# A change to a kernel

A Trainium2 kernel in raw Bass. Each change is traced through the code before it is run; then its result is given, and at the end why.

## The inputs

From the reference program:

~~~python
D_MODEL = 1024
BATCH = 1
SEQ = 512
DEPTH = 1
D_CONV = D_MODEL
CONV_A_WIDTH = 31
D_RNN = 1536
N_RNN_HEADS = 16
RNN_HEAD_DIM = D_RNN // N_RNN_HEADS
CONV_B_WIDTH = 4
LRU_C = 8.0
D_FF = 4 * D_MODEL
EPS = 1e-6
SPLITS = (D_CONV, D_CONV, D_RNN, D_RNN, D_MODEL, D_MODEL)
D_IN = sum(SPLITS)
DEPTH_2 = 2
N_A_LAYERS = DEPTH_2 // 2
N_B_LAYERS = DEPTH_2 - N_A_LAYERS
HGRN_EXPAND = 128
HGRN_HEADS = D_MODEL // HGRN_EXPAND
HGRN_DK = HGRN_EXPAND
HGRN_DV = D_MODEL // HGRN_HEADS
HGRN_CHUNK = 64
MLA_HEADS = 16
MLA_NOPE = 128
MLA_ROPE = 64
MLA_V = 128
MLA_Q_LORA = 256
MLA_KV_LORA = 256
ROPE_THETA = 10000.0
QBLOCK = 128
D_FF_2 = 4 * D_MODEL
_drawn_inputs = setup_inputs
def setup_inputs(seed=0):
    out = dict(first_inputs(seed))
    for name, value in second_inputs(seed + 1).items():
        if name != "x":
            out[name + "_2"] = value
    return out
def setup_inputs(seed=0):
    import zlib
    import numpy as np
    out = dict(_drawn_inputs(seed))
    spreads = {}
    factors = {'g_mix': 4.281,
     'conv_a_b': 2.858,
     'ln_g': 5.279,
     'ln_b': 6.024,
     'b_rg_a': 8.0,
     'b_rg_x': 8.0,
     'g_mlp': 2.754,
     'hgrn_norm_2': 3.411,
     'hgrn_g_norm_2': 4.615,
     'mla_norm_2': 8.0,
     'mla_q_norm_2': 8.0,
     'kv_in_norm_2': 8.0,
     'kv_norm_2': 8.0,
     'final_norm_2': 8.806,
     'mlp_norm_2': 3.877}
    for name, (base, spread) in spreads.items():
        noise = np.random.default_rng([zlib.crc32(name.encode()), seed]).standard_normal(out[name].shape)
        drawn = base * np.exp(spread * noise) if base else spread * noise
        out[name] = __import__('jax').numpy.asarray(drawn.astype(out[name].dtype))
    for name, factor in factors.items():
        out[name] = (out[name] * factor).astype(out[name].dtype)
    return out
~~~

## The kernel

This version passes the check below. Parts that the changes do not touch are left out, as marked.

~~~python
from contextlib import ExitStack
import numpy as np
import concourse.bass as bass
from concourse import mybir
P = 128
T = 512
TB = T // P
D = 1024
KD = D // P
D_RNN = 1536
RT = D_RNN // P
TAPS_A = 31
# ... lines 13 to 20 left out
LEVELS = (64, 32, 16, 8, 4, 2, 1)
X_BANKS = (2, 3, 4, 5, 6, 7, 2, 3)
Y_BANKS = (4, 5, 6, 0, 1, 2, 3, 4)
LN_EXP = "natural_log_exp_and_others"
# ... lines 25 to 43 left out
N_COLUMNS = _at
# ... lines 45 to 68 left out
def build_program(nc, a, out):
    ctx = ExitStack()
    with ctx:
        top = [nc.sbuf_base + (-nc.sbuf_base) % 32]
        def place(name, shape, dt, at=None):
# ... lines 74 to 78 left out
        def sem(name):
            return ctx.enter_context(nc.semaphore(name))
        raw, _ = place("raw", [P, 2, 2048], F32)
        w_hi, _ = place("w_hi", [P, 2, 2048], F32R)
        w_lo, _ = place("w_lo", [P, 2, 2048], F32R)
        vec, _ = place("vec", [P, N_COLUMNS], F32)
        ident, _ = place("ident", [P, P], F32)
        ones, _ = place("ones", [P, P], F32)
        small, _ = place("small", [P, 128], F32)
        tmp, a_tmp = place("tmp", [P, 4, T], F32)
        rst, a_rst = place("rst", [P, 2, T], F32)
        X, _ = place("X", [P, KD, T], F32)
        XH, a_xh = place("XH", [P, KD, T], F32R)
        XL, _ = place("XL", [P, KD, T], F32R)
        S = top[0]
        TILE = T * 4
        x_tm, _ = place("x_tm", [P, TB, D], F32, S)
        CO, _ = place("CO", [P, KD, T], F32, S)
        MH, _ = place("MH", [P, KD, T], F32R, S)
        V, _ = place("V", [P, RT, T], F32, S + 8 * TILE)
        VGH, _ = place("VGH", [P, RT, T], F32R, S + 8 * TILE)
        G, _ = place("G", [P, RT, T], F32, S + 20 * TILE)
        VGL, _ = place("VGL", [P, RT, T], F32R, S + 20 * TILE)
        XBR_MORE = RT * 4 * 4
        XBR, _ = place("XBR", [P, RT, 4 + T], F32, S + 20 * TILE)
        SBG, _ = place("SBG", [P, KD, T], F32, S + 32 * TILE + XBR_MORE)
        ML, _ = place("ML", [P, KD, T], F32R, S + 32 * TILE + XBR_MORE)
        XHU, _ = place("XHU", [P, KD, T], F32R, S + 8 * TILE)
        XLU, _ = place("XLU", [P, KD, T], F32R, S + 32 * TILE + XBR_MORE)
        GA, _ = place("GA", [P, KD, T], F32, S + 40 * TILE + XBR_MORE)
        M, _ = place("M", [P, KD, T], F32, S + 40 * TILE + XBR_MORE)
        PAD = TAPS_A - 1
        UP, _ = place("UP", [P, 2, PAD + T], F32, a_tmp)
        VH, _ = place("VH", [P, 3, T], F32R, S + 32 * TILE + XBR_MORE)
        VL, _ = place("VL", [P, 3, T], F32R, S + 35 * TILE + XBR_MORE)
# ... lines 114 to 118 left out
        FH, _ = place("FH", [P, KD, T], F32R, S)
        FL, _ = place("FL", [P, KD, T], F32R, S + KD * TILE)
        base = S
        OH, _ = place("OH", [P, KD, T], F32R, base)
        OL, _ = place("OL", [P, KD, T], F32R, base + 8 * TILE)
# ... lines 124 to 139 left out
        AH, _ = place("AH", [P, HEADS_M, T], F32R, a_xh)
        AL, _ = place("AL", [P, HEADS_M, T], F32R, S)
        base = S + 16 * TILE
        KN, _ = place("KN", [P, 4, T], F32, base)
        QN, _ = place("QN", [P, 4, T], F32, base + 4 * TILE)
        VT, _ = place("VT", [P, TB, 512], F32, base + 8 * TILE)
        TRIANGLE = TB * (TB + 1) // 2 * P
        PM, _ = place("PM", [P, 2, TRIANGLE], F32, base + 12 * TILE)
        PT, _ = place("PT", [P, TRIANGLE], F32, base + 17 * TILE)
        QR, _ = place("QR", [P, 4, T], F32, base + 20 * TILE)
        KR, _ = place("KR", [P, T], F32, base + 24 * TILE)
        KR_ODD, _ = place("KR_ODD", [P, T], F32, a_rst + TILE)
# ... lines 152 to 155 left out
        CKH, _ = place("CKH", [P, 2, T], F32R, base + 28 * TILE)
        CKL, _ = place("CKL", [P, 2, T], F32R, base + 30 * TILE)
        CQH, _ = place("CQH", [P, 2, T], F32R, a_tmp)
        CQL, _ = place("CQL", [P, 2, T], F32R, a_tmp + 2 * TILE)
        CQ, _ = place("CQ", [P, 8, T], F32, S + 8 * TILE)
        CK, _ = place("CK", [P, 8, T], F32, S)
# ... lines 162 to 166 left out
        ps = ctx.enter_context(nc.psum_tensor("ps", [P, 8, T], F32))
        raw_in = [sem("raw_in_0"), sem("raw_in_1")]
        hi_done = sem("hi_done")
        lo_done = sem("lo_done")
        halves = sem("halves")
        parts_in = sem("parts_in")
# ... lines 173 to 178 stand in the diff
            if name not in S_:
                S_[name] = sem(name)
# ... lines 181 to 188 stand in the diff
        }
        def att(name, value):
            return s_(taken_over[name][0]), value + taken_over[name][1]
        kinds = {
            "norm": ["n_mix"],
            "scaled": ["n_mlp0", "n_hg", "n_mlp1", "n_mla", "n_kv", "n_mlp2"],
            "small": ["cq", "ckv"],
            "mlp": ["mlp0", "mlp1", "mlp2"],
            "sum": ["wo", "hwo", "mwo"],
        }
        kind_of = {n: kind for kind, stages in kinds.items() for n in stages}
        def signals(n, what):
            if kind_of[n] == "norm":
                return {"sq": TB, "mean": 1, "ln": 1, "inv": 1}.get(what, KD)
            if kind_of[n] == "scaled":
                if what in ("hi", "lo"):
                    return KD
                return 0 if n in ("n_hg", "n_mla") else {"sq": KD, "add": KD - 1, "mean": 1, "ln": 1, "inv": 1}[what]
            if kind_of[n] == "small":
                return 1 if what in ("mean", "ln", "inv") else 2
            return {"mlp": {"t": 4 + 32, "sq": 32, "fh": 32, "fl": 4 + 32, "dn": 4 + 32}, "sum": {"x": 4 + KD}}[kind_of[n]][what]
        def sig(n, what):
            return s_(kind_of[n] + "_" + what)
        def at(n, what, value):
            stages = kinds[kind_of[n]]
            return sig(n, what), value + sum(signals(m, what) for m in stages[:stages.index(n)])
        def half_at(c, j=1):
            return 2 * c + (5 + j)
        def col(name, k=0, n=1):
            return vec[:, COLUMN[name] + k:COLUMN[name] + k + n]
# ... lines 219 to 244 left out
        def norm_dve(dve, n, gain, between):
            for k in range(KD + 1):
                if k == 4:
                    between()
                if k < KD:
                    if k >= 2:
                        dve.wait_ge(*at(n, "lo", k - 1))
                    dve.scalar_tensor_tensor(tmp[:, 2 + k % 2], X[:, k], col(gain, k), rst[:, 1], ALU.mult, ALU.mult)\
                        .then_inc(sig(n, "t"), 1)
                if k >= 1:
                    dve.wait_ge(*at(n, "hi", k))
                    dve.tensor_tensor(XL[:, k - 1], tmp[:, 2 + (k - 1) % 2], XH[:, k - 1].bitcast(F32),
                                      ALU.subtract).then_inc(sig(n, "lo"), 1)
        def scaled_act(act, n, k, ready, gain, off=0, xh=XH):
            act.wait_ge(*ready)
            act.activation(xh[:, k], X[:, k], ACT.Copy, scale=col(gain, off + k)).then_inc(sig(n, "hi"), 1)
        def square_act(act, n, k):
            if k >= 4:
                act.wait_ge(*at(n, "add", k - 4 + (k == 4)))
            act.activation(tmp[:, k % 4], X[:, k], ACT.Square).then_inc(sig(n, "sq"), 1)
# ... lines 265 to 268 left out
        def scaled_dve(dve, n, k, gain, off=0, xh=XH, xl=XL):
            dve.wait_ge(*at(n, "hi", k + 1))
            dve.scalar_tensor_tensor(xl[:, k], X[:, k], col(gain, off + k), xh[:, k].bitcast(F32), ALU.mult,
                                     ALU.subtract).then_inc(sig(n, "lo"), 1)
        def square_dve(dve, n, k):
# ... lines 274 to 278 left out
            dve.tensor_tensor(rst[:, 0], rst[:, 0] if k >= 2 else tmp[:, 0], tmp[:, k % 4], ALU.add)\
                .then_inc(sig(n, "add"), 1)
        def squares_pe(pe, n):
            pe.wait_ge(*at(n, "add", KD - 1))
            pe.matmul(ps[:, 7], ones[:], rst[:, 0], start=True, stop=True).then_inc(sig(n, "mean"), 1)
        block = ctx.enter_context(nc.Block())
# ... lines 285 to 294 stand in the diff
                if not waited:
                    slot_free(c)
                v = raw[:, s].rearrange("p (k n) -> p k n", k=8)
                for h in range(2):
                    sp.dma_start(v[:, 4 * h:4 * h + 4],
                                 w[bass.ds(row0 + 512 * h, 512), bass.ds(col0, 256)]
                                 .rearrange("(k p) n -> p k n", p=P)).then_inc(raw_in[s], 16)
            def load1(c, s, w, col0, kt):
                slot_free(c)
                v = raw[:, s, 0:kt * P].rearrange("p (k n) -> p k n", k=kt)
                for h in range(2):
                    sp.dma_start(v[:, h * kt // 2:(h + 1) * kt // 2],
                                 w[h * kt * P // 2:(h + 1) * kt * P // 2, bass.ds(col0, P)]
                                 .rearrange("(k p) n -> p k n", p=P)).then_inc(raw_in[s], 16)
            w_in = a["w_in"]
            def load_band(c, s, i):
                slot_free(c)
                for h in range(2):
                    sp.dma_start(raw[:, s, h * 7 * P:(h + 1) * 7 * P], a["bands"][i][:, h * 7 * P:(h + 1) * 7 * P])\
# ... lines 314 to 321 stand in the diff
                if kind == "band":
                    load_band(c, c % 2, i)
                else:
                    load8(c, c % 2, w_in, Z_COLUMN[kind] + 256 * i)
            c = FIRST["bo"]
            with sp.Fori(0, 4) as i:
                for s in range(2):
                    load1(2 * i + c + s, s, a["w_b_out"], i * 256 + P * s, RT)
            sp.wait_ge(s_("lru_done"), 3 + RT)
            sp.dma_start(X[:], x_keep).then_inc(s_("x_back"), 16)
            c = FIRST["ya"]
            with sp.Fori(0, 2) as i:
                for s in range(2):
                    load8(2 * i + c + s, s, a["w_a_out"], i * 512 + 256 * s)
            c = FIRST["wo"]
            with sp.Fori(0, 2) as i:
# ... lines 338 to 349 left out
            with sp.Fori(0, HEADS_H) as h:
                for s, ws in enumerate((("hgrn_w_q_2", "hgrn_w_f_2"), ("hgrn_w_g_2", "hgrn_w_i_2"))):
                    slot_free(2 * h + c + s)
                    sp.sem_inc(s_("slot_seen"), 1)
                    v = raw[:, s].rearrange("p (k n) -> p k n", k=8)
                    for n, w in enumerate(ws):
                        sp.dma_start(v[:, :, n * P:(n + 1) * P],
                                     a[w][:, bass.ds(h * P, P)].rearrange("(k p) n -> p k n", p=P)).then_inc(raw_in[s], 16)
# ... lines 358 to 373 left out
            with sp.Fori(0, 4) as i:
# ... lines 375 to 381 left out
                sp.wait_ge(parts_in, i * 64 + 64)
                sp.sem_inc(raw_in[0], 32)
                slot_free(2 * i + c + 1)
                sp.sem_inc(s_("slot_seen"), 1)
                for h, w in enumerate(("kv_w_uk_2", "kv_w_uv_2")):
                    sp.dma_start(raw[:, 1, h * 1024:(h + 1) * 1024].rearrange("p (k n) -> p k n", k=2),
                                 a[w][:, bass.ds(i * 512, 512)].rearrange("(k p) n -> p k n", p=P))\
                        .then_inc(raw_in[1], 16)
# ... lines 390 to 396 left out
            for half in range(2):
                for b, (ready, n) in enumerate((("y_act", 1), ("y_dve", 1), ("y_act", 2), ("y_dve", 2))):
                    sp.wait_ge(s_(ready), 2 * half + n)
                    cols = slice(512 * half, 512 * half + 512)
                    sp.dma_start(out[0, b * P:(b + 1) * P, cols], y_tm[:, b, cols]).then_inc(out_done, 16)
            sp.wait_ge(out_done, 16 * 2 * TB)
        @block.gpsimd
        def _(pool):
            pool.sem_inc(lo_done, 2)
            def split_lo(c, s):
                pool.wait_ge(hi_done, c + 1)
                pool.tensor_tensor(w_lo[:, s], raw[:, s], w_hi[:, s].bitcast(F32), ALU.subtract)\
# ... lines 409 to 411 left out
                    split_lo(2 * i + s, s)
        @block.scalar
        def _(act):
            def split_hi(c, s):
# ... lines 416 to 442 stand in the diff
                + [(XBR[:, j, 4:4 + T], ACT.Identity, 2 * KD + j) for j in range(4)]
            def columns_scaled(ns):
                for n in ns:
                    dst, func, bias = SCALED[n]
                    act.wait_ge(s_("z_scaled"), n + 1)
                    act.activation(dst, dst, func, bias=col("b_in", bias)).then_inc(ev, 1)
            def scaled_hi(ks):
                for k in ks:
                    act.wait_ge(*at("n_mix", "t", k + 1))
                    act.activation(XH[:, k], tmp[:, 2 + k % 2], ACT.Copy).then_inc(sig("n_mix", "hi"), 1)
            split_hi(2, 0)
            columns_scaled((0, 1))
            scaled_hi(range(4))
            split_hi(3, 1)
# ... lines 457 to 463 left out
            def z_act(c, kind, i):
                dst, off, func, bias = KINDS[kind]
                if (kind, i) == ("gb", 0):
                    act.wait_ge(s_("v_done"), RT)
                if kind == "sa":
                    act.wait_ge(s_("u_done"), 2 * i + 2)
                for j in range(2):
                    t = 2 * i + j
                    act.wait_ge(halves, half_at(c, j))
# ... lines 473 to 476 left out
            def band_act(c, i):
# ... lines 478 to 480 left out
                act.wait_ge(halves, half_at(c, 0))
# ... lines 482 to 603 left out
            def gates_act(h, first=False):
                act.wait_ge(s_("h_f0"), h + 1)
                act.activation(HF[:], HF[:], ACT.Sigmoid).then_inc(s_("hf_sg"), 1)
                act.wait_ge(s_("hf_sg"), h + 1)
                act.activation(HF[:], HF[:], ACT.Identity, scale=small[:, bass.ds(h + 112, 1)],
                               bias=small[:, bass.ds(h + 88, 1)]).then_inc(s_("hf_f"), 1)
                if not first:
                    act.wait_ge(s_("h_g"), 8 * h - 7)
                    act.wait_ge(s_("h_qk"), 14 * h)
                act.wait_ge(s_("hf_f"), h + 1)
                act.activation(HK[:], HF[:], ACT.Identity, scale=-1.0, bias=ones[:, 0:1]).then_inc(s_("hk_done"), 1)
                act.wait_ge(s_("h_q0"), h + 1)
                act.activation(HQ[:], HZ[:], ACT.Silu).then_inc(s_("hq_done"), 1)
# ... lines 617 to 619 left out
            def decays_act(h, n, first=False):
# ... lines 621 to 624 left out
                act.activation(HEB[:, n], HF[:], ACT.Exp).then_inc(s_("h_eb"), 1)
                act.wait_ge(s_("h_kd_arg"), h + 1)
                act.activation(HKD[:, n], HKD[:, n], ACT.Exp).then_inc(s_("h_kd_e"), 1)
                if first:
                    split_hi(c + 3, 1)
                for l in range(len(LEVELS)):
                    act.wait_ge(s_("h_arg"), 14 * h + 2 * l + 2)
                    act.activation(HE[:, l], HE[:, l], ACT.Exp).then_inc(s_("h_e"), 1)
            def square_out(h):
                act.wait_ge(s_("h_o"), h + 1)
                act.activation(tmp[:, 0], ps[:, 6], ACT.Square).then_inc(s_("h_sq"), 1)
            def root_out(h):
                act.wait_ge(s_("h_mean"), h + 1)
                act.activation(rst[:, 0], ps[:, 7], ACT.Ln, bias=col("eps"), scale=1.0 / P).then_inc(s_("h_ms"), 1)
                act.wait_ge(s_("h_ms"), h + 2)
                act.activation(rst[:, 1], rst[:, 0], ACT.Exp, scale=-0.5).then_inc(s_("h_inv"), 1)
            def out_act(h):
                act.wait_ge(s_("h_t2"), h + 1)
                act.activation(OH[:, bass.ds(h, 1)], tmp[:, 1:2], ACT.Copy).then_inc(s_("oh_done"), 1)
            def head_act(h, n, more=True, first=False):
                if not first:
                    root_out(h - 1)
                if not first:
                    split_hi(2 * h + c + 3, 1)
                    out_act(h - 1)
                if more and not first:
                    split_hi(2 * h + c + 4, 0)
                act.wait_ge(s_("h_vt"), h + 1)
# ... lines 653 to 662 stand in the diff
                else:
                    act.preload_act_table_set(LN_EXP)
                    split_hi(2 * h + c + 4, 0)
                square_out(h)
            act.sem_inc(s_("h_ms"), 1)
            gates_act(0, first=True)
# ... lines 669 to 673 left out
            head_act(7, 1, more=False)
            root_out(7)
            out_act(7)
            split_hi(FIRST["hwo"] + 3, 1)
            sum_act("hwo", 4, "n_mlp1", "mlp_norm_2", begun=2)
            act.dma_start(cos_t[:], a["cos"]).then_inc(consts_in, 16)
            act.dma_start(sin_t[:], a["sin"]).then_inc(consts_in, 16)
            act.dma_start(swap_t[:], a["swap"]).then_inc(consts_in, 16)
            act.dma_start(neg_t[:], a["neg"]).then_inc(consts_in, 16)
# ... lines 683 to 693 left out
            def small_squares(n, W):
                for k in range(2):
                    act.wait_ge(*at(n, "c", k + 1))
                    act.activation(W[:, 4 + k], W[:, k], ACT.Square).then_inc(sig(n, "sq"), 1)
# ... lines 698 to 710 left out
            act.sem_inc(att("a_ptc", 0)[0], 2)
# ... lines 712 to 773 left out
            def after_mlp2(k):
# ... lines 775 to 777 left out
                act.activation(tmp[:, k % 4], X[:, k], ACT.Square).then_inc(s_("y_sq"), 1)
                act.activation(X[:, k], X[:, k], ACT.Copy, scale=col("final_norm_2", k)).then_inc(s_("y_gain"), 1)
            mlp_act("mlp2", after_mlp2)
            act.preload_act_table_set(LN_EXP)
            act.wait_ge(s_("y_mean"), 1)
            act.activation(small[:, 96:100], ps[:, 7, 0:TB], ACT.Ln, bias=col("eps"), scale=1.0 / D)\
                .then_inc(s_("y_inv"), 1)
            act.wait_ge(s_("y_inv"), 1)
            act.activation(small[:, 100:104], small[:, 96:100], ACT.Exp, scale=-0.5).then_inc(s_("y_inv"), 1)
            act.wait_ge(s_("y_inv"), 2)
            for n in range(0, 2 * TB, 2):
                act.wait_ge(s_("y_turned"), n + 1)
                act.activation(y_half(n), ps[:, Y_BANKS[n]], ACT.Copy, scale=small[:, 100 + n % TB:101 + n % TB])\
                    .then_inc(s_("y_act"), 1)
# ... lines 792 to 797 stand in the diff
            nl, ab, e, sm = small[:, 0:12], small[:, 12:24], small[:, 24:36], small[:, 36:48]
            zz, rr, ch = small[:, 48:60], small[:, 72:84], small[:, 60:72]
# ... lines 800 to 827 stand in the diff
            lc.wait()
            lc.put(dve.reciprocal(rr, sm))
            lc.wait()
            lc.put(dve.tensor_tensor(zz, e, rr, ALU.mult))
# ... lines 832 to 838 left out
            lc.wait()
            lc.put(dve.scalar_tensor_tensor(rr, rr, 1.0, zz, ALU.add, ALU.mult))
            lc.put(dve.tensor_scalar(nl, nl, 0.0, -4.0, ALU.max, ALU.mult))
            lc.wait()
# ... lines 843 to 848 stand in the diff
            SCALED = [CO[:, 0], CO[:, 1], GA[:, 0], GA[:, 1]] + [XBR[:, j, 4:4 + T] for j in range(4)]
            def columns_scaled(ns):
                for n in ns:
                    dve.wait_ge(halves, half_at(n // 2, n % 2))
                    dve.tensor_tensor(SCALED[n], ps[:, n % 4], rst[:, 1], ALU.mult).then_inc(s_("z_scaled"), 1)
            columns_scaled((0, 1))
            norm_dve(dve, "n_mix", "g_mix", lambda: columns_scaled((2, 3)))
            columns_scaled((4, 5))
            dve.wait_ge(*at("n_mix", "lo", KD))
            dve.memset(UP[:, :, 0:PAD], 0.0).then_inc(s_("pads"), 1)
            dve.wait_ge(s_("pads"), 2)
            cs = s_("conv")
            ev = s_("z_evac")
            def gated(i):
                for n in range(2):
                    t = 2 * i + n
                    dve.wait_ge(ev, evacuated("g", t))
                    dve.tensor_tensor(UP[:, n, PAD:PAD + T], CO[:, t], GA[:, t], ALU.mult).then_inc(s_("u_done"), 1)
            def conv_a(i, taps):
                base = i * (2 * TAPS_A + 2)
                for tap in taps:
                    for n in range(2):
# ... lines 871 to 875 left out
                        if tap == 0:
                            dve.wait_ge(s_("u_done"), t + 1)
                            dve.tensor_scalar(acc, src, w, col("conv_a_b", t), ALU.mult, ALU.add).then_inc(cs, 1)
# ... lines 879 to 913 left out
                    dve.tensor_scalar(VH[:, j], V[:, 3 * i + j], 1.0, None, ALU.mult).then_inc(s_("vh_done"), 1)
# ... lines 915 to 941 left out
                    dve.tensor_tensor(G[:, t], G[:, t], V[:, t], ALU.mult).then_inc(s_("vg_t"), 1)
                for j, t, n in tiles:
                    dve.wait_ge(s_("vg_t"), n)
                    dve.tensor_scalar(VGH[:, t], G[:, t], 1.0, None, ALU.mult).then_inc(s_("vg_hi"), 1)
# ... lines 946 to 978 left out
            for k in range(1, KD):
                if k >= 2:
                    dve.wait_ge(s_("mu_add"), k - 1)
                dve.tensor_tensor(rst[:, 0], rst[:, 0] if k >= 2 else CO[:, 0], CO[:, k], ALU.add)\
                    .then_inc(s_("mu_add"), 1)
            def out_b(ts):
                for t in ts:
                    dve.wait_ge(halves, half_at(FIRST["bo"] + t))
                    dve.wait_ge(ev, evacuated("sb", t))
                    dve.tensor_tensor(SBG[:, t], ps[:, (Z_TILES + t) % 4], SBG[:, t], ALU.mult).then_inc(s_("yb_evac"), 1)
            out_b(range(1))
            dve.wait_ge(s_("mu_done"), 1)
            for k in range(KD):
                dve.tensor_tensor(CO[:, k], CO[:, k], rst[:, 1], ALU.subtract).then_inc(s_("xc_done"), 1)
            out_b(range(1, 2))
            for k in range(1, KD):
                dve.wait_ge(s_("xc_sq"), k + 1)
                if k >= 2:
                    dve.wait_ge(s_("xc_add"), k - 1)
                dve.tensor_tensor(rst[:, 0], rst[:, 0] if k >= 2 else tmp[:, 0], tmp[:, k % 3], ALU.add)\
                    .then_inc(s_("xc_add"), 1)
            out_b(range(2, 4))
            dve.wait_ge(s_("ln_inv"), 2)
            for k in range(KD):
                dve.scalar_tensor_tensor(CO[:, k], CO[:, k], col("ln_g", k), rst[:, 1], ALU.mult, ALU.mult)\
                    .then_inc(s_("ln_y"), 1)
            out_b(range(4, 5))
            for k in range(KD):
# ... lines 1007 to 1012 stand in the diff
                    dve.wait_ge(ev, evacuated("sa", t))
                    dve.tensor_tensor(M[:, t], M[:, t], ps[:, 4 + t % 4], ALU.mult).then_inc(s_("ma_done"), 1)
                    dve.wait_ge(s_("ma_done"), t + 1)
                    dve.wait_ge(s_("yb_evac"), t + 1)
                    dve.tensor_tensor(M[:, t], M[:, t], SBG[:, t], ALU.add).then_inc(s_("m_done"), 1)
                for t in (2 * j, 2 * j + 1):
                    dve.wait_ge(s_("mh_done"), t + 1)
# ... lines 1020 to 1027 stand in the diff
                    else:
                        dve.wait_ge(halves, half_at(c + k // 2, k % 2) if per == 2 else half_at(c + k))
                    dve.tensor_tensor(X[:, k], X[:, k], ps[:, banks[k]], ALU.add).then_inc(xs, 1)
                    if k:
                        after(k - 1)
                    if k in (5, 7):
                        dve.wait_ge(*at(n, "x", k + 5))
                        dve.sem_inc(sig(m, "dn"), 2)
                after(KD - 1)
            def mlp_dve(n, after):
                c = FIRST[n]
                def up(q):
                    with dve.Fori(0, 2) as i:
                        for j in range(4):
                            f = 8 * q + 4 * i + j
                            t, t2 = tmp[:, j % 2:j % 2 + 1], tmp[:, 2 + j % 2:3 + j % 2]
                            dve.wait_ge(halves, half_at(8 * q + 2 * i + c + j // 2, j % 2))
                            dve.wait_ge(*at(n, "fl", f + 3))
                            dve.scalar_tensor_tensor(t, ps[:, j:j + 1], 0.0, rst[:, 1:2], ALU.max, ALU.mult)\
                                .then_inc(sig(n, "t"), 1)
                            dve.wait_ge(*at(n, "t", f + 5))
                            dve.tensor_tensor(t2, t, t, ALU.mult).then_inc(sig(n, "sq"), 1)
                            dve.wait_ge(*at(n, "sq", f + 1))
                            dve.wait_ge(*at(n, "fh", f + 1))
                            dve.tensor_tensor(FL[:, bass.ds(4 * i + j, 1)], t2, FH[:, bass.ds(4 * i + j, 1)].bitcast(F32),
                                              ALU.subtract).then_inc(sig(n, "fl"), 1)
                with dve.Fori(0, 3) as q:
                    up(q)
                    with dve.Fori(0, 2) as i:
                        for j in range(4):
                            dve.wait_ge(halves, half_at(8 * q + 2 * i + c + 4 + j // 2, j % 2))
                            dve.tensor_tensor(X[:, bass.ds(4 * i + j, 1)], X[:, bass.ds(4 * i + j, 1)], ps[:, j:j + 1],
                                              ALU.add).then_inc(sig(n, "dn"), 1)
                up(3)
                for k in range(KD):
                    dve.wait_ge(halves, half_at(c + 28 + k // 2, k % 2))
                    dve.tensor_tensor(X[:, k], X[:, k], ps[:, k % 4], ALU.add).then_inc(sig(n, "dn"), 1)
# ... lines 1065 to 1067 left out
            def sum_scaled(st, per, banks_free, n, gain, off=0, xh=XH, xl=XL, **how):
                m = n[2:]
                dve.sem_inc(sig(m, "fl"), 4)
                dve.sem_inc(sig(m, "t"), 4)
                def after(k):
                    scaled_dve(dve, n, k, gain, off, xh, xl)
                    square_dve(dve, n, k)
# ... lines 1075 to 1081 stand in the diff
                .then_inc(s_("f_gain"), 1)
            def after_mlp0(k):
                dve.wait_ge(*at("n_hg", "hi", k + 1))
                dve.scalar_tensor_tensor(XL[:, k], X[:, k], small[:, 48 + k:49 + k], XH[:, k].bitcast(F32), ALU.mult,
                                         ALU.subtract).then_inc(sig("n_hg", "lo"), 1)
                if k == 0:
                    return
                for n, acc in enumerate((HZ, HF)):
# ... lines 1090 to 1092 left out
                    dve.tensor_tensor(acc[:], acc[:] if k >= 2 else tmp[:, 2 * n], tmp[:, 2 * n + k % 2], ALU.add)\
# ... lines 1094 to 1097 left out
            dve.wait_ge(consts_in, 32 + 32)
# ... lines 1099 to 1106 left out
            dve.tensor_scalar(small[:, 112:120], small[:, 88:96], -1.0, 1.0, ALU.mult, ALU.add).then_inc(s_("h_ready"), 1)
# ... lines 1108 to 1112 left out
            dve.tensor_tensor(rst[:, 1], rst[:, 1], FR[:], ALU.mult).then_inc(s_("f_sums"), 1)
# ... lines 1114 to 1152 left out
            def to_end_dve(h, n):
                dve.wait_ge(s_("h_scan"), h + 1)
                b4 = HF[:].rearrange("p (c t) -> p c t", t=P)
                last = b4[:, :, P - 1:P].to_broadcast([P, TB, P])
                dve.tensor_tensor(HKD[:, n].rearrange("p (c t) -> p c t", t=P), last, b4, ALU.subtract)\
                    .then_inc(s_("h_kd_arg"), 1)
            def decays_dve(h, levels):
                for l in levels:
                    m = LEVELS[l]
# ... lines 1162 to 1164 left out
                    dve.tensor_tensor(ev[:, :, 0], ref, bv[:, :, 0], ALU.subtract).then_inc(s_("h_arg"), 1)
                    dve.tensor_tensor(ev[:, :, 1], bv[:, :, 1], ref, ALU.subtract).then_inc(s_("h_arg"), 1)
            def rest_dve(h, n):
                dve.wait_ge(halves, half_at(2 * h + c + 1, 1))
                dve.tensor_tensor(HVF[:], ps[:, 3], HR[:], ALU.mult).then_inc(s_("h_vf"), 1)
                dve.tensor_tensor(HGATE[:, n], ps[:, 2], HR[:], ALU.mult).then_inc(s_("h_g0"), 1)
# ... lines 1171 to 1185 stand in the diff
                dve.wait_ge(lo_done, FIRST["hwo"] + s + 3)
                for half, w in enumerate((w_hi, w_lo)):
                    dve.tensor_copy(XH[:, 6 + s, half * 256:half * 256 + 256], w[:, s, 7 * 256:8 * 256])\
                        .then_inc(s_("h_kept"), 1)
            def head_dve(h, n, more=True):
                if more:
                    gates_dve(h + 1)
                levels_dve(h, range(4))
                if more:
# ... lines 1195 to 1200 left out
                if more:
# ... lines 1202 to 1209 left out
                if more:
# ... lines 1211 to 1213 left out
                    decayed_dve(h + 1, 1 - n)
                dve.wait_ge(s_("h_inv"), h + 1)
                dve.scalar_tensor_tensor(tmp[:, 1], ps[:, 6], col("hgrn_g_norm_2"), rst[:, 1], ALU.mult, ALU.mult)\
# ... lines 1217 to 1219 left out
                dve.tensor_tensor(tmp[:, 1], tmp[:, 1], HGATE[:, n], ALU.mult).then_inc(s_("h_t2"), 1)
                dve.wait_ge(s_("oh_done"), h + 1)
                dve.tensor_tensor(OL[:, bass.ds(h, 1)], tmp[:, 1:2], OH[:, bass.ds(h, 1)].bitcast(F32), ALU.subtract)\
                    .then_inc(s_("ho_done"), 1)
                dve.scalar_tensor_tensor(X[:, bass.ds(h, 1)], X[:, bass.ds(h, 1)], dcol("g_final", h),
                                         FR[:].rearrange("p (a t) -> p a t", a=1), ALU.mult, ALU.mult)
            dve.sem_inc(s_("h_t1"), 1)
            gates_dve(0)
            floor_dve(0)
            scan_dve(0)
# ... lines 1230 to 1237 stand in the diff
            head_dve(6, 0)
            head_dve(7, 1, more=False)
            sum_scaled("hwo", 2, (s_("ho_done"), HEADS_H), "n_mlp1", "mlp_norm_2", banks=range(KD),
                       closed=lambda k: (s_("h_closed"), k + 1))
# ... lines 1242 to 1247 left out
            dve.wait_ge(*at("n_kv", "inv", 1))
            c = FIRST["kvq"]
            def small_copy(n, W, bank, ready):
                for k in range(2):
                    dve.wait_ge(halves, ready[k])
                    dve.tensor_tensor(W[:, k], ps[:, bank + k], rst[:, 1], ALU.mult).then_inc(sig(n, "c"), 1)
            def small_norm_dve(n, W, gain, hi, lo):
                dve.wait_ge(*at(n, "inv", 1))
                for k in range(2):
                    dve.scalar_tensor_tensor(W[:, 2 + k], W[:, k], col(gain, k), W[:, 6], ALU.mult, ALU.mult)\
                        .then_inc(sig(n, "t"), 1)
                for k in range(2):
                    dve.wait_ge(*at(n, "hi", k + 1))
                    dve.tensor_tensor(lo[:, k], W[:, 2 + k], hi[:, k].bitcast(F32), ALU.subtract).then_inc(sig(n, "lo"), 1)
# ... lines 1262 to 1264 left out
            dve.wait_ge(halves, half_at(c + 3))
            dve.tensor_tensor(QR[:, 2], ps[:, 2], rst[:, 1], ALU.mult).then_inc(s_("kr_raw"), 1)
            dve.wait_ge(consts_in, 32 + 32 + 64)
# ... lines 1268 to 1283 left out
            dve.sem_inc(att("al_done", 0)[0], 1)
# ... lines 1285 to 1288 left out
                    dve.tensor_tensor(rst[:, 0], ps[:, 6 + h], sin_t[:], ALU.mult).then_inc(att("qr_a", 0)[0], 1)
                    dve.tensor_tensor(QR[:, h], QR[:, 2 + h], cos_t[:], ALU.mult).then_inc(att("qr_a", 0)[0], 1)
                    dve.wait_ge(*att("qr_a", 4 * i + 2 * h + 2))
                    dve.tensor_tensor(QR[:, h], QR[:, h], rst[:, 0], ALU.add).then_inc(att("qr_done", 0)[0], 1)
# ... lines 1293 to 1343 left out
        def _(pe):
# ... lines 1345 to 1364 left out
            def half8(s, n, bank, xh, xl):
                product(ps[:, bank], w8(w_hi, s, n), w8(w_lo, s, n), tiles(xh), tiles(xl)).then_inc(halves, 1)
            def pair(s, bank, xh, xl, ready=None, ks=range(KD)):
                h = [w8(w_hi, s, n) for n in range(2)]
                l = [w8(w_lo, s, n) for n in range(2)]
                for k in ks:
                    if ready is not None:
                        pe.wait_ge(*ready(k))
                    for n in range(2):
# ... lines 1374 to 1377 left out
                        if k == KD - 1:
                            mm.then_inc(halves, 1)
            def turn_x(k):
                pe.wait_ge(x_in[k // 2], 16)
                if k >= 6:
                    pe.wait_ge(s_("x_fm"), k - 5)
                for b in range(TB):
# ... lines 1385 to 1392 stand in the diff
                        pe.matmul(ps[:, n], w, XHU[:, k], start=k == 0, stop=False)
                        pe.matmul(ps[:, n], w, XLU[:, k], start=False, stop=False)
            def first_lo(ks):
                chunk_in(0)
                for k in ks:
                    for n in range(2):
                        mm = pe.matmul(ps[:, n], w8(w_lo, 0, n)[k], XHU[:, k], start=False, stop=k == KD - 1)
                        if k == KD - 1:
                            mm.then_inc(halves, 1)
            for k in range(4):
                turn_x(k)
            first_hi(range(2))
            for k in range(4, 6):
                turn_x(k)
# ... lines 1407 to 1414 stand in the diff
            half8(1, 0, 2, XHU, XLU)
            pe.wait_ge(s_("r_diag"), TB)
            for b in range(TB):
                mm = pe.matmul(ps[:, 7, b * P:(b + 1) * P], ones[:], tmp[:, 0, b * P:(b + 1) * P], start=True, stop=True)
            mm.then_inc(sig("n_mix", "mean"), 1)
            half8(1, 1, 3, XHU, XLU)
            for j in range(2):
                chunk_in(2 + j)
                pe.wait_ge(s_("z_evac"), 4 + 2 * j + 2)
                half8(j, 0, 2 * j, XHU, XLU)
                half8(j, 1, 2 * j + 1, XHU, XLU)
            def plain(c, iters, ev, xh, xl, ready=None, begun=0):
                with pe.Fori(begun, iters) as i:
                    for j in range(2):
                        chunk_in(2 * i + c + j)
                        pe.wait_ge(*ev(4 * i + 2 * j + 2))
                        if j == 0 and ready is not None:
# ... lines 1432 to 1435 left out
            def band_pe(c, i):
                chunk_in(c)
                pe.wait_ge(s_("vl_done"), 3 * i + 3)
                for gate in range(2):
# ... lines 1440 to 1446 left out
                    mm.then_inc(halves, 1)
# ... lines 1448 to 1457 left out
            for c, (kind, i) in enumerate(Z_ORDER):
# ... lines 1459 to 1465 left out
            for j in range(KD):
                chunk_in(c + j)
                if j < 4:
                    pe.wait_ge(s_("z_evac"), Z_TILES + j + 1)
                else:
# ... lines 1471 to 1490 stand in the diff
                chunk_in(c + j)
                if j >= 2:
                    pe.wait_ge(s_("ma_done"), 2 * j - 2)
                bank = 4 + 2 * (j % 2)
                if j == 0:
                    pair(0, bank, XH, XL, lambda k: (s_("ul_done"), k + 1))
# ... lines 1497 to 1499 left out
            def single(c, kt, ev, xh, xl, banks=(0, 1, 2, 3), ready=None, begun=0):
                def four(i, first=0):
                    for j in range(first, 4):
                        chunk_in(4 * i + c + j)
                        pe.wait_ge(*ev(4 * i + j + 1))
                        h, l = w1(w_hi, j % 2, kt), w1(w_lo, j % 2, kt)
                        for k in range(kt):
# ... lines 1507 to 1510 left out
                            if k in (kt // 2 - 1, kt - 1):
                                mm.then_inc(halves, 1)
# ... lines 1513 to 1557 left out
            def out_slices(n, bank, ks):
                chunk_in(c_o + n)
                last = ks[-1] == (6 if n < 2 else 7)
# ... lines 1561 to 1709 left out
            pe.sem_inc(att("a_pt", 0)[0], 8)
            pe.sem_inc(att("a_pv", 0)[0], 1)
# ... lines 1712 to 1877 left out
def pack_vectors(inputs):
    cols = []
# ... lines 1880 to 1888 left out
    return np.ascontiguousarray(np.concatenate(cols, axis=1))
# ... lines 1890 to 1909 left out
~~~

## The check

Each version is built for the chip and then run in the instruction-level simulator with its race detector on. The run must end, and the outputs must be finite and agree with the reference within bounds. A version can fail by a data race, a semaphore race, a deadlock, NaN or inf, wrong values, a read of memory that it has not written, or a refusal by the build. The simulator fills memory that was never written with NaN and refuses most reads of bytes that still belong to an earlier tile.

## Change 1, to the kernel above

~~~diff
--- before.py
+++ after.py
@@ -173,6 +173,7 @@
         consts_in = sem("consts_in")
         x_in = [sem(f"x_in_{n}") for n in range(4)]
         ident_in = sem("ident_in")
+        gains_in = sem("gains_in")
         out_done = sem("out_done")
         S_ = {}
         def s_(name):
@@ -181,8 +182,8 @@
             return S_[name]
         taken_over = {
             "a_exp": ("lru_b", RT), "a_mask": ("lru_e", RT), "a_max": ("lru_iv", RT),
-            "a_pm": ("lru_m1", RT), "a_pt": ("lru_r", 0), "a_ptc": ("lru_s", RT), "a_pv": ("lru_t", RT),
-            "a_qk": ("lru_x", 0), "a_rs": ("vg_hi", RT), "ah_done": ("vg_t", RT), "al_done": ("vh_done", RT),
+            "a_pm": ("lru_m1", RT), "a_pt": ("ln_u", KD), "a_ptc": ("lru_s", RT), "a_pv": ("lru_t", RT),
+            "a_qk": ("ln_y", KD), "a_rs": ("vg_hi", RT), "ah_done": ("vg_t", RT), "al_done": ("vh_done", RT),
             "kn_done": ("vl_done", RT), "qn_done": ("gb_zz", 0), "qr_a": ("gb_p", 0),
             "qr_done": ("gb_th", 0), "qr_raw": ("gb_g", 0), "qr_swap": ("u_done", KD),
             "vt_done": ("x_fm", KD), "qn_mm": ("xc_sq", KD), "vt_mm": ("xc_add", KD - 1),
@@ -285,10 +286,6 @@
         @block.sync
         def _(sp):
             sp.dma_start(ident[:], a["ident"]).then_inc(ident_in, 16)
-            sp.dma_start(vec[:], a["vectors"]).then_inc(consts_in, 16)
-            def load_x(h):
-                cols = slice(h * 256, h * 256 + 256)
-                sp.dma_start(x_tm[:, :, cols], a["x"][:, :, cols].rearrange("b (t p) d -> p (b t) d", p=P)).then_inc(x_in[h], 16)
             def slot_free(c):
                 sp.wait_ge(lo_done, c + 1)
             def load8(c, s, w, col0, row0=0, waited=False):
@@ -314,8 +311,7 @@
                         .then_inc(raw_in[s], 16)
             load8(0, 0, w_in, 0)
             sp.dma_start(ones[:], a["ones"]).then_inc(consts_in, 16)
-            for h in range(4):
-                load_x(h)
+            sp.dma_start(vec[:, 64:], a["vectors"][:, 64:]).then_inc(consts_in, 16)
             for c, (kind, i) in enumerate(Z_ORDER):
                 if c == 0:
                     continue
@@ -416,27 +412,38 @@
                 act.wait_ge(raw_in[s], 16 * (c - s) + 32)
                 act.wait_ge(halves, 2 * c + 2)
                 act.activation(w_hi[:, s], raw[:, s], ACT.Copy).then_inc(hi_done, 1)
-            split_hi(0, 0)
-            act.wait_ge(consts_in, 32)
+            def load_x(h):
+                cols = slice(h * 256, h * 256 + 256)
+                act.dma_start(x_tm[:, :, cols], a["x"][:, :, cols].rearrange("b (t p) d -> p (b t) d", p=P)).then_inc(x_in[h], 16)
+            load_x(0)
+            act.dma_start(vec[:, 0:64], a["vectors"][:, 0:64]).then_inc(gains_in, 16)
+            for h in range(1, 4):
+                load_x(h)
+            act.preload_act_table_set(LN_EXP)
+            act.wait_ge(raw_in[0], 16)
+            act.wait_ge(halves, 2)
+            act.activation(w_hi[:, 0, 0:1024], raw[:, 0, 0:1024], ACT.Copy).then_inc(s_("w_first"), 1)
+            act.wait_ge(raw_in[0], 32)
+            act.activation(w_hi[:, 0, 1024:2048], raw[:, 0, 1024:2048], ACT.Copy).then_inc(hi_done, 1)
+            act.wait_ge(gains_in, 16)
             act.sem_inc(s_("z_evac"), 4)
             for k in range(KD):
                 act.wait_ge(s_("x_turned"), k + 1)
                 act.activation(XHU[:, k], ps[:, X_BANKS[k]], ACT.Copy, scale=col("g_mix", k)).then_inc(s_("xu_hi"), 1)
             split_hi(1, 1)
+            act.wait_ge(s_("lam_abs"), 2)
+            act.activation(small[:, 24:36], small[:, 12:24], ACT.Exp, scale=-1.0).then_inc(s_("lam_e"), 1)
             act.wait_ge(s_("x_fm"), KD)
             act.dma_start(x_keep, X[:]).then_inc(s_("x_kept"), 16)
             n = "n_mix"
             for b in range(TB):
                 act.activation(GA[:, 2 * b:2 * b + 2].rearrange("p a t -> p (a t)"), x_tm[:, b], ACT.Square,
                                accum_out=small[:, 96 + b:97 + b]).then_inc(sig(n, "sq"), 1)
-            act.preload_act_table_set(LN_EXP)
             act.wait_ge(*at(n, "sq", TB))
             act.activation(small[:, 100:104], small[:, 96:100], ACT.Ln, bias=col("eps"), scale=1.0 / D)\
                 .then_inc(sig(n, "ln"), 1)
             act.wait_ge(*at(n, "ln", 1))
             act.activation(small[:, 104:108], small[:, 100:104], ACT.Exp, scale=-0.5).then_inc(sig(n, "inv"), 1)
-            act.wait_ge(s_("lam_abs"), 2)
-            act.activation(small[:, 24:36], small[:, 12:24], ACT.Exp, scale=-1.0).then_inc(s_("lam_e"), 1)
             ev = s_("z_evac")
             SCALED = [(CO[:, 0], ACT.Identity, 0), (CO[:, 1], ACT.Identity, 1), (GA[:, 0], ACT.Sigmoid, KD),
                       (GA[:, 1], ACT.Sigmoid, KD + 1)] \
@@ -653,10 +660,10 @@
                 act.activation(HV[:, n].rearrange("p b v -> p (b v)"), ps[:, 5], ACT.Copy).then_inc(s_("h_v"), 1)
                 act.wait_ge(s_("h_kt"), h + 1)
                 act.activation(HKT[:].rearrange("p b d -> p (b d)"), ps[:, 7, 0:384], ACT.Copy).then_inc(s_("h_kt_c"), 1)
+                if more:
+                    gates_act(h + 1)
                 if first:
                     split_hi(2 * h + c + 4, 0)
-                if more:
-                    gates_act(h + 1)
                 out_gate_act(h, n)
                 if more:
                     decays_act(h + 1, 1 - n)
@@ -792,6 +799,21 @@
         @block.vector
         def _(dve):
             dve.memset(XBR[:, :, 0:4], 0.0).then_inc(s_("pads"), 1)
+            dve.wait_ge(gains_in, 16)
+            def low_half(k):
+                dve.wait_ge(s_("xu_hi"), k + 1)
+                dve.scalar_tensor_tensor(XLU[:, k], ps[:, X_BANKS[k]], col("g_mix", k), XHU[:, k].bitcast(F32), ALU.mult,
+                                         ALU.subtract).then_inc(s_("xu_lo"), 1)
+            def keep_x(k):
+                dve.tensor_copy(X[:, k], ps[:, X_BANKS[k]]).then_inc(s_("x_fm"), 1)
+            for k in range(4):
+                low_half(k)
+            for k in (0, 1):
+                keep_x(k)
+            for k in range(4, KD):
+                low_half(k)
+            for k in range(2, KD):
+                keep_x(k)
             dve.wait_ge(consts_in, 32)
             lam = Count(dve, "lam_abs")
             chain = Count(dve, "chain")
@@ -800,28 +822,6 @@
             lam.put(dve.tensor_scalar(nl, col("lam", 0, 12), -1.0, None, ALU.mult))
             lam.wait()
             lam.put(dve.tensor_tensor(ab, nl, col("lam", 0, 12), ALU.max))
-            def low_half(k):
-                dve.wait_ge(s_("xu_hi"), k + 1)
-                dve.scalar_tensor_tensor(XLU[:, k], ps[:, X_BANKS[k]], col("g_mix", k), XHU[:, k].bitcast(F32), ALU.mult,
-                                         ALU.subtract).then_inc(s_("xu_lo"), 1)
-            def keep_x(k):
-                dve.tensor_copy(X[:, k], ps[:, X_BANKS[k]]).then_inc(s_("x_fm"), 1)
-            for k in (0, 1):
-                low_half(k)
-            for k in (0, 1):
-                keep_x(k)
-            for k in (2, 3, 4, 5):
-                low_half(k)
-            for k in (2, 3):
-                keep_x(k)
-            for k in (6, 7):
-                low_half(k)
-            for k in (4, 5, 6, 7):
-                keep_x(k)
-            dve.wait_ge(*at("n_mix", "inv", 1))
-            for b in range(TB):
-                dve.tensor_scalar(tmp[:, 0, b * P:(b + 1) * P], ident[:], small[:, 104 + b:105 + b], None, ALU.mult)\
-                    .then_inc(s_("r_diag"), 1)
             lc = chain
             dve.wait_ge(s_("lam_e"), 1)
             lc.put(dve.tensor_scalar(sm, e, 2.0, None, ALU.add))
@@ -843,6 +843,10 @@
             dve.scalar_tensor_tensor(ch, rr, -8.0, nl, ALU.mult, ALU.add).then_inc(s_("ch_done"), 1)
             dve.wait_ge(s_("ch_done"), 1)
             dve.tensor_scalar(e, ch, 2.0, None, ALU.mult).then_inc(s_("ch_done"), 1)
+            dve.wait_ge(*at("n_mix", "inv", 1))
+            for b in range(TB):
+                dve.tensor_scalar(tmp[:, 0, b * P:(b + 1) * P], ident[:], small[:, 104 + b:105 + b], None, ALU.mult)\
+                    .then_inc(s_("r_diag"), 1)
             dve.wait_ge(*at("n_mix", "mean", 1))
             dve.tensor_copy(rst[:, 1], ps[:, 7]).then_inc(s_("r_row"), 1)
             dve.wait_ge(s_("r_row"), 1)
@@ -1007,6 +1011,8 @@
                 dve.wait_ge(s_("uh_done"), k + 1)
                 dve.tensor_tensor(XL[:, k], CO[:, k], XH[:, k].bitcast(F32), ALU.subtract).then_inc(s_("ul_done"), 1)
             out_b(range(5, KD))
+            dve.wait_ge(s_("yb_evac"), KD)
+            dve.sem_inc(sig("wo", "x"), 4)
             for j in range(4):
                 for t in (2 * j, 2 * j + 1):
                     dve.wait_ge(halves, half_at(FIRST["ya"] + j, t % 2))
@@ -1020,8 +1026,9 @@
                     dve.tensor_tensor(ML[:, t], M[:, t], MH[:, t].bitcast(F32), ALU.subtract).then_inc(s_("ml_done"), 1)
             def residual(n, c, per, banks_free, m, after, banks=(0, 1, 2, 3) * 2, closed=None):
                 xs = sig(n, "x")
-                dve.wait_ge(*banks_free)
-                dve.sem_inc(xs, 4)
+                if banks_free is not None:
+                    dve.wait_ge(*banks_free)
+                    dve.sem_inc(xs, 4)
                 for k in range(KD):
                     if closed is not None and k < 4:
                         dve.wait_ge(*closed(k))
@@ -1075,7 +1082,7 @@
                 residual(st, FIRST[st], per, banks_free, m, after, **how)
                 dve.wait_ge(*at(n, "inv", 1))
             dve.wait_ge(s_("x_back"), 16)
-            sum_scaled("wo", 2, (s_("yb_evac"), KD), "n_mlp0", "g_mlp")
+            sum_scaled("wo", 2, None, "n_mlp0", "g_mlp")
             dve.tensor_tensor(small[:, 48:56], col("g_final", 0, 8), col("hgrn_norm_2", 0, 8), ALU.mult)\
                 .then_inc(s_("f_gain"), 1)
             dve.tensor_tensor(small[:, 80:88], col("hgrn_lb_logits_2", 0, 8), col("hgrn_lb_logits_2", 8, 8), ALU.subtract)\
@@ -1171,15 +1178,18 @@
             def keys_to_end_dve(h, n):
                 dve.wait_ge(s_("h_kd_e"), h + 1)
                 dve.tensor_tensor(HKD[:, n], HKD[:, n], HK[:], ALU.mult).then_inc(s_("h_kd"), 1)
-            def decayed_dve(h, n):
+            def decayed_dve(h, n, levels=range(len(LEVELS)), last=True):
                 dve.wait_ge(s_("hq_done"), h + 1)
-                for l, m in enumerate(LEVELS):
+                for l in levels:
+                    m = LEVELS[l]
                     ev = HE[:, l].rearrange("p (g u t) -> p g u t", u=2, t=m)
                     qv = HQ[:].rearrange("p (g u t) -> p g u t", u=2, t=m)
                     kv = HK[:].rearrange("p (g u t) -> p g u t", u=2, t=m)
                     dve.wait_ge(s_("h_e"), 7 * h + l + 1)
                     dve.tensor_tensor(ev[:, :, 0], ev[:, :, 0], kv[:, :, 0], ALU.mult).then_inc(s_("h_qk"), 1)
                     dve.tensor_tensor(ev[:, :, 1], ev[:, :, 1], qv[:, :, 1], ALU.mult).then_inc(s_("h_qk"), 1)
+                if not last:
+                    return
                 dve.wait_ge(s_("h_eb"), h + 1)
                 dve.tensor_tensor(HQD[:, n], HQ[:], HEB[:, n], ALU.mult).then_inc(s_("h_qd"), 1)
             def keep_dve(s):
@@ -1230,8 +1240,9 @@
             to_end_dve(0, 0)
             decays_dve(0, range(len(LEVELS)))
             keys_to_end_dve(0, 0)
+            decayed_dve(0, 0, range(1), last=False)
             rest_dve(0, 0)
-            decayed_dve(0, 0)
+            decayed_dve(0, 0, range(1, len(LEVELS)))
             with dve.Fori(0, HEADS_H // 2 - 1) as i:
                 for n in range(2):
                     head_dve(2 * i + n, n)
@@ -1385,8 +1396,8 @@
                     mm = pe.transpose(ps[:, X_BANKS[k], b * P:(b + 1) * P], x_tm[:, b, k * P:(k + 1) * P], ident[:])
                 mm.then_inc(s_("x_turned"), 1)
             def first_hi(ks):
-                pe.wait_ge(hi_done, 1)
                 for k in ks:
+                    pe.wait_ge(*((s_("w_first"), 1) if k < 4 else (hi_done, 1)))
                     pe.wait_ge(s_("xu_lo"), k + 1)
                     for n in range(2):
                         w = w8(w_hi, 0, n)[k]
@@ -1407,8 +1418,9 @@
             first_hi(range(2, 4))
             for k in range(6, KD):
                 turn_x(k)
+            first_hi(range(4, 6))
             first_lo(range(4))
-            first_hi(range(4, KD))
+            first_hi(range(6, KD))
             first_lo(range(4, KD))
             chunk_in(1)
             pe.wait_ge(s_("x_fm"), KD)
@@ -1471,20 +1483,20 @@
                     pe.wait_ge(s_("yb_evac"), j - 3)
                 h, l = w1(w_hi, j % 2, RT), w1(w_lo, j % 2, RT)
                 for k in range(RT):
+                    if (j, k) == (2, 3):
+                        pe.wait_ge(s_("conv"), KD * (TAPS_A + 1))
+                        pe.wait_ge(s_("mu_add"), KD - 1)
+                        pe.matmul(ps[:, 7], ones[:], rst[:, 0], start=True, stop=True).then_inc(s_("mu_mm"), 1)
+                    if (j, k) == (4, 6):
+                        pe.wait_ge(s_("xc_add"), KD - 1)
+                        pe.wait_ge(s_("mu_done"), 1)
+                        pe.matmul(ps[:, 7], ones[:], rst[:, 0], start=True, stop=True).then_inc(s_("var_mm"), 1)
                     if j == 0:
                         pe.wait_ge(s_("vg_lo"), k + 1)
                     mm = product(ps[:, (Z_TILES + j) % 4], [h[k]], [l[k]], [VGH[:, k]], [VGL[:, k]],
                                  start=k == 0, stop=k == RT - 1)
                     if k in (RT // 2 - 1, RT - 1):
                         mm.then_inc(halves, 1)
-                if j == 1:
-                    pe.wait_ge(s_("conv"), KD * (TAPS_A + 1))
-                    pe.wait_ge(s_("mu_add"), KD - 1)
-                    pe.matmul(ps[:, 7], ones[:], rst[:, 0], start=True, stop=True).then_inc(s_("mu_mm"), 1)
-                if j == 3:
-                    pe.wait_ge(s_("xc_add"), KD - 1)
-                    pe.wait_ge(s_("mu_done"), 1)
-                    pe.matmul(ps[:, 7], ones[:], rst[:, 0], start=True, stop=True).then_inc(s_("var_mm"), 1)
             c = FIRST["ya"]
             pe.wait_ge(s_("ln_inv"), 1)
             for j in range(4):
~~~

### Trace

1. The diff in order.
 - `gains_in` is new; `a_pt` and `a_qk` move from `lru_r`, `lru_x` (offset 0) to `ln_u`, `ln_y` (offset KD).
 - Sync queue: the `vec` load and `load_x` leave; `vec[:, 64:]` is loaded on `consts_in`.
 - Scalar: `load_x` and `vec[:, 0:64]` are issued here. The first weight split becomes two halves with `w_first`, the table preload moves up, and the `lam_e` Exp moves ahead of the squares.
 - `head_act`: `gates_act(h + 1)` moves before a `split_hi`.
 - Vector: `low_half`/`keep_x` come first, then lambda; `r_diag` moves later.
 - `sig("wo","x")` gets its 4 earlier, and `residual` accepts None.
 - `decayed_dve` is split by levels; level 0 runs before `rest_dve(0, 0)`.
 - PE: `first_hi` waits on `w_first`, its order changes, and `mu_mm`/`var_mm` move inside the k loop.

2. Taken-over semaphores. `ln_y` gets one increment per k from `for k in range(KD)`, so 8 = KD, matching the offset. The increments of `ln_u` are in left-out lines, so its total cannot be counted here.

3. Constants. `consts_in` receives 16 from `ones` and 16 from `vec[:, 64:]`, and the vector engine waits for 32, the total of both. `gains_in` has one DMA and waits for 16. The scalar engine no longer waits on `consts_in`; does it read `col("eps")` or `col("b_in")` too early? Its `act.wait_ge(s_("lam_abs"), 2)` now precedes the Ln, and `lam_abs` reaches 2 only after `dve.wait_ge(consts_in, 32)`, so later columns are ordered. The earlier `col("g_mix", k)` needs g_mix inside columns 0 to 63. The column table is left out.

4. The first weight chunk. `load8(0, 0, w_in, 0)` issues two DMAs back to back: h=0 into `v[:, 0:4]`, h=1 into `v[:, 4:8]`. Each ends in `.then_inc(raw_in[s], 16)`, both on `raw_in[0]`, with no wait between them. The old consumer, `split_hi(0, 0)`, waited for `16 * (0 - 0) + 32` = 32, the sum of both. The new consumer does `act.wait_ge(raw_in[0], 16)` and then reads `raw[:, 0, 0:1024]`, the bytes of h=0 only (4 × 256 = 1024).
 Can 16 be reached without h=0 complete? Each DMA's 16 is composed of per-engine +1 increments, and the Trainium skill's DMA page says that two DMAs in flight on one semaphore let early completions of the later one fill the count of the earlier, with stale data read as a result. It also says that completion is not FIFO per issuing engine. For example, 10 increments from h=0 and 6 from h=1 meet the 16.
 Is there another order on h=0 for this read? `act.wait_ge(halves, 2)` is an initial credit unrelated to the load. The following `raw_in[0] >= 32` comes after the read. Nothing closes this one: a wait for 16 can be met by increments of either DMA.

5. Does the passing code contain such partial waits in what is printed? `split_hi` waits for the full 32 of a chunk, and the next load into that slot waits `slot_free`. `x_in` has one semaphore per load although all four are on one queue, and `ident_in` is separate. `parts_in` waits for 64 per iteration. So the printed waits use whole totals, and step 4 is a new kind of wait.

6. Downstream of `w_first`: PE waits `w_first` for k < 4, columns k·256 up to 1024, which match the first Copy. The pool engine waits `hi_done`; ScalarE is strict FIFO, so the first Copy precedes it. The range is right; only its input is unprotected.

7. PE start order against vector. PE: turn 0-3, hi 0-1, turn 4-5, hi 2-3, turn 6-7, hi 4-5. `turn_x(6)` waits `x_fm` 1 and `turn_x(7)` waits 2. Vector does `low_half` 0-3, then `keep_x` 0 and 1, giving 1 and 2. `low_half(4)` and `low_half(5)` need only turns 4 and 5, and 6 and 7 need the turns just released. No cycle. Bank 2 is rewritten after `keep_x(0)`, which itself follows `xu_hi` 1. Groups in banks 0 and 1 stay clear of `X_BANKS` (2 to 7). `first_lo` stops at k=7 last.

8. Lambda. The scalar engine waits `lam_abs` after issuing all `xu_hi`, and vector reaches lambda after all `keep_x`, which needs only those. Vector then waits `lam_e` and, later, `inv`, both issued in that order by the scalar engine. `small` columns 0 to 83 and 96 to 107 do not overlap.

9. The `wo` credits. `dve.wait_ge(s_("yb_evac"), KD)` stands directly before `sem_inc(..., 4)`, so banks 0 to 3 are drained. `residual` skips both for None; the total stays 4 + KD.

10. `decayed_dve` level 0 needs `h_e` 1, which follows `split_hi(c + 3, 1)`. That waits for halves 2c + 8, which is `half_at(c + 1, 1)`, the same value `rest_dve(0, 0)` waits for, so the early call does not need `rest_dve` itself. `h_qk` still grows 2 per level, 14 in all. The moved `gates_act(1)` depends on `h_g`, whose producer is left out.

11. Mean matmuls. At (2, 3) and (4, 6) PE writes bank 7 while accumulating in a bank of 0 to 3, so no accumulation bits are disturbed. Chunk 4 needs `yb_evac` 1, which `out_b(range(1))` supplies before `mu_done`. `mu_mm` now also needs `chunk_in(c + 2)` and `var_mm` `chunk_in(c + 4)`; the scalar engine's order of those splits against its mean work is left out, so a deadlock there stays open.

12. Weighing. The one fault shown by printed lines is step 4: `act.wait_ge(raw_in[0], 16)` on a semaphore that two unordered DMAs raise. It is met at the very start, before the places in steps 10 and 11. The consequence would be a read of unlanded `raw`, but the wait itself is ambiguous, so a semaphore race is the likelier first report. The remaining doubt is whether the checker treats same-queue DMAs as ordered. The forecast is a failure by semaphore race.

Verdict before the run: it fails with a semaphore race (chance of passing: 30 in 100).

### Result

The version failed with a semaphore race.

~~~text
SemaphoreRace: Activation (I-850) waits for semaphore $100 raw_in_0 >= 16, which can be met by SP (I-128) (incremented it to 16) and also by SP (I-129) (incremented it to 32): on hardware the wait may pass after either.
~~~

## Trying a fix

Step 4 found it: I-128 and I-129 are the two halves of `load8(0, 0, w_in, 0)`, and either can supply the 16 on `raw_in_0`. The halves need separate counts. `out_done` is idle until the outputs; a new semaphore might exceed what the kernel can allocate.

~~~diff
--- before.py
+++ after.py
@@ -289,5 +289,5 @@
             def slot_free(c):
                 sp.wait_ge(lo_done, c + 1)
-            def load8(c, s, w, col0, row0=0, waited=False):
+            def load8(c, s, w, col0, row0=0, waited=False, second=None):
                 if not waited:
                     slot_free(c)
@@ -296,5 +296,6 @@
                     sp.dma_start(v[:, 4 * h:4 * h + 4],
                                  w[bass.ds(row0 + 512 * h, 512), bass.ds(col0, 256)]
-                                 .rearrange("(k p) n -> p k n", p=P)).then_inc(raw_in[s], 16)
+                                 .rearrange("(k p) n -> p k n", p=P))\
+                        .then_inc(second if second is not None and h == 1 else raw_in[s], 16)
             def load1(c, s, w, col0, kt):
                 slot_free(c)
@@ -310,5 +311,5 @@
                     sp.dma_start(raw[:, s, h * 7 * P:(h + 1) * 7 * P], a["bands"][i][:, h * 7 * P:(h + 1) * 7 * P])\
                         .then_inc(raw_in[s], 16)
-            load8(0, 0, w_in, 0)
+            load8(0, 0, w_in, 0, second=out_done)
             sp.dma_start(ones[:], a["ones"]).then_inc(consts_in, 16)
             sp.dma_start(vec[:, 64:], a["vectors"][:, 64:]).then_inc(consts_in, 16)
@@ -396,5 +397,5 @@
                     cols = slice(512 * half, 512 * half + 512)
                     sp.dma_start(out[0, b * P:(b + 1) * P, cols], y_tm[:, b, cols]).then_inc(out_done, 16)
-            sp.wait_ge(out_done, 16 * 2 * TB)
+            sp.wait_ge(out_done, 16 * 2 * TB + 16)
         @block.gpsimd
         def _(pool):
@@ -424,5 +425,6 @@
             act.wait_ge(halves, 2)
             act.activation(w_hi[:, 0, 0:1024], raw[:, 0, 0:1024], ACT.Copy).then_inc(s_("w_first"), 1)
-            act.wait_ge(raw_in[0], 32)
+            act.wait_ge(out_done, 16)
+            act.sem_inc(raw_in[0], 16)
             act.activation(w_hi[:, 0, 1024:2048], raw[:, 0, 1024:2048], ACT.Copy).then_inc(hi_done, 1)
             act.wait_ge(gains_in, 16)
~~~

`raw_in[0]` at 16 now means the first half alone, and `out_done` at 16 the second. The scalar engine restores 32 before the Copy that lets chunk 2 load, so later totals hold. Output DMAs follow `y_act`, hence the early wait; the last wait becomes 144. A left-out use of `out_done`, or the deadlock left open in step 11, could still fail it, but a pass is likelier. Chance of passing: 77 in 100.

The patched version passed the check.

The run bears out the fault and the patch in the simulator; the patched version was not run on a chip. It cures the fault: the scalar engine can still split the first half before the second lands. `out_done` now carries a load as well as the outputs. That it is "idle until the outputs" rests partly on left-out lines, as the forecast allows. A semaphore kept for one half would serve too, if the kernel can still allocate one.

## Why change 1 failed

The deciding rule stands in the message and in the Trainium skill's DMA page: completion is not FIFO per issuing engine, and two DMAs in flight on one semaphore can fill each other's count. Before the change, `split_hi(0, 0)` waited for the sum of both halves, so their order did not matter.

A chip could be harmed (not run): by the skill, such a wait can pass with stale bytes in the destination, and the wrong weights would go into `w_hi`.

The trace in hindsight. The forecast was right, and step 4 decided it; its sums hold. Steps 2, 3, 10 and 11 left points open on left-out lines: the total of `ln_u`, whether g_mix lies in columns 0 to 63, the producer of `h_g`, and the scalar order around the mean matmuls. The patched version leaves all of these as change 1 made them and passed, so the simulator found no failure there. The doubt about same-queue DMAs is settled for this wait: the checker does not take the increments of the two DMAs on `raw_in_0` as ordered.

To carry over. When a wait for all of several DMAs on one semaphore is split to start on the first part, check whether the smaller count can come from another DMA in flight on that semaphore; issue order on one queue does not exclude it.
